# A change to a kernel

A Trainium2 kernel in raw Bass. Each change is traced through the code before it is run; then its result is given, and at the end why.

## The inputs

From the reference program:

~~~python
D_MODEL = 1024
BATCH = 1
SEQ = 256
DEPTH = 2
CTX_LEN = 256
GRID_W = 64
GLA_HEADS = 4
GLA_DK = 64
GLA_DV = 128
GLA_KW = GLA_HEADS * GLA_DK
GLA_VW = GLA_HEADS * GLA_DV
DECAY_RANK = 16
GATE_NORMALIZER = 16.0
CHUNK = 64
CONV_CH = D_MODEL - GLA_VW
CONV_K = 3
MIX_W = GLA_VW + CONV_CH
PROJ_SIZES = (GLA_KW, GLA_KW, GLA_VW, GLA_VW, DECAY_RANK, DECAY_RANK, CONV_CH, CONV_CH, CONV_CH)
PROJ_W = sum(PROJ_SIZES)
D_FF = 2816
N_EXPERTS = 8
TOP_K = 2
D_FF_EXPERT = 3584
N_DENSE = (DEPTH + 1) // 2
N_MOE = DEPTH // 2
EPS = 1e-6
kernel_name = "hybrid_gla_shortconv_moe_dit"
_drawn_inputs = setup_inputs
def setup_inputs(seed: int = 0) -> dict:
    key = jax.random.key(seed)
    ks = iter(jax.random.split(key, 32))
    nrm = lambda shape, scale: jax.random.normal(next(ks), shape, jnp.float32) * scale
    gain = lambda shape: 1.0 + nrm(shape, 0.02)
    d = D_MODEL
    return {
        "x": nrm((BATCH, SEQ, d), 1.0),
        "c": nrm((BATCH, d), 1.0),
        "ctx": nrm((BATCH, CTX_LEN, d), 1.0),
        "c_ctx": nrm((d,), 1.0),
        "w_mod": nrm((DEPTH, d, 6 * d), d ** -0.5),
        "b_mod": nrm((DEPTH, 6 * d), 0.02),
        "g_mix_pre": gain((DEPTH, d)),
        "g_mix_post": gain((DEPTH, d)),
        "w_in": nrm((DEPTH, d, PROJ_W), d ** -0.5),
        "w_decay": nrm((DEPTH, 2, DECAY_RANK, GLA_KW), DECAY_RANK ** -0.5),
        "b_decay": nrm((DEPTH, 2, GLA_KW), 0.5),
        "gla_norm": gain((DEPTH, GLA_DV)),
        "conv_w": nrm((DEPTH, CONV_K, CONV_CH), CONV_K ** -0.5),
        "w_out": nrm((DEPTH, MIX_W, d), MIX_W ** -0.5),
        "g_ffn_pre": gain((DEPTH, d)),
        "g_ffn_post": gain((DEPTH, d)),
        "w1": nrm((N_DENSE, d, D_FF), d ** -0.5),
        "w3": nrm((N_DENSE, d, D_FF), d ** -0.5),
        "w2": nrm((N_DENSE, D_FF, d), D_FF ** -0.5),
        "w_router": nrm((N_MOE, d, N_EXPERTS), d ** -0.5),
        "e_w1": nrm((N_MOE, N_EXPERTS, d, D_FF_EXPERT), d ** -0.5),
        "e_w3": nrm((N_MOE, N_EXPERTS, d, D_FF_EXPERT), d ** -0.5),
        "e_w2": nrm((N_MOE, N_EXPERTS, D_FF_EXPERT, d), D_FF_EXPERT ** -0.5),
    }
def setup_inputs(seed=0):
    import zlib
    import numpy as np
    out = dict(_drawn_inputs(seed))
    spreads = {}
    factors = {'gla_norm': 4.047}
    for name, (base, spread) in spreads.items():
        noise = np.random.default_rng([zlib.crc32(name.encode()), seed]).standard_normal(out[name].shape)
        drawn = base * np.exp(spread * noise) if base else spread * noise
        out[name] = __import__('jax').numpy.asarray(drawn.astype(out[name].dtype))
    for name, factor in factors.items():
        out[name] = (out[name] * factor).astype(out[name].dtype)
    return out
~~~

## The kernel

This version passes the check below. Parts that the changes do not touch are left out, as marked.

~~~python
from contextlib import ExitStack
import numpy as np
import concourse.bass as bass
from concourse import mybir
F32 = mybir.dt.float32
BF16 = mybir.dt.bfloat16
F32R = mybir.dt.float32r
I32 = mybir.dt.int32
U8 = mybir.dt.uint8
ALU = mybir.AluOpType
ACT = mybir.ActivationFunctionType
LOG_AND_EXP = "natural_log_exp_and_others"
AX_X = mybir.AxisListType.X
P = 128
D = 1024
KD = D // P
CTX, SEQ = 256, 256
TOK = CTX + SEQ
TT = SEQ // P
DEPTH = 2
HEADS, DK, DV = 4, 64, 128
RT = HEADS * DK // P
RANK = 16
CHUNK = 64
NCH = TOK // CHUNK
NG = TOK // P
GATE_NORM = 16.0
EPS = 1e-6
DFF = 2816
JF = DFF // P
NE = 8
DFE = 3584
JE = DFE // P
LEVELS = [32, 16, 8, 4, 2, 1]
COL = {"qk": 0, "v": 512, "g": 1024, "a": 1536, "B": 1568, "C": 2080, "h": 2592}
BM, GMP, GMO, GFP, GFO, BD, GN, CW, CC, CX = 0, 48, 56, 64, 72, 80, 84, 85, 97, 105
VROWS = 113
MODS = {"start": (0, 1, 2, 3), "keys": (9, 10, 11), "added": (0, 1, 2), "states": (3, 4, 5), "outputs": (6, 7, 8),
        "residual": (9, 10, 11)}
SLOTS = 5
CHUNKW = KD * 512
UNITS = 2 * JF
BLK = 512
NB = DFE // BLK
PIECES = 6
PIECE = 4 * BLK
ESLOTS = 2 * SLOTS
FEW = 64
STEPS = 2 * NB
def by_width(eng, chosen, few, mid, big):
    with eng.If(chosen < FEW + 1):
        few()
    with eng.Else():
        with eng.If(chosen < P + 1):
            mid()
        with eng.Else():
            big()
# ... lines 58 to 60 left out
    def use(name, bank, *chunks):
        uses.append((name, bank, chunks))
    def rot():
        turn[0] += 1
        return (turn[0] - 1) % 4
    def mods(layer, chunks, banks=None):
        at = [0]
        def nxt():
            at[0] += 1
            return rot() if banks is None else banks[(at[0] - 1) % len(banks)]
# ... lines 71 to 147 left out
def hybrid_backbone(nc, x, c, ctx_in, c_ctx, w_mod, b_mod, g_mix_pre, g_mix_post, w_in, w_decay, b_decay, gla_norm,
# ... lines 149 to 151 left out
    chunk_order, chunk_last = [], {}
# ... lines 153 to 167 left out
    with ExitStack() as stack:
        def sb(name, shape, dt=F32):
            return stack.enter_context(nc.sbuf_tensor(name, shape, dt))
        def sem(name):
            return stack.enter_context(nc.semaphore(name))
        def sb_twice(name, shape):
            with nc.sbuf_tensor(name + "_rounded", shape, F32R) as rounded:
                pass
            return sb(name, shape), rounded
        ring, ring_r = sb_twice("ring", [P, SLOTS * CHUNKW + 1024])
        xT = sb("xT", [P, KD, TOK])
        hT, x_low = sb_twice("hT", [P, KD, TOK])
        mixT, x_high = sb_twice("mixT", [P, KD, TOK])
        with nc.sbuf_tensor("below_rounded", [P, JF * TOK], F32):
            with nc.sbuf_tensor("work_rounded", [P, 14336 - JF * TOK], F32R) as work_r:
                pass
        work = sb("work", [P, 14336])
        sq = sb("sq", [P, 2, TOK])
        rs = sb("rs", [P, 2, TOK])
        tmp = sb("tmp", [P, 2, TOK])
        ident = sb("ident", [P, P])
        ones = sb("ones", [P, P])
        masks = sb("masks", [P, len(LEVELS), P], U8)
# ... lines 191 to 202 left out
        ps = [stack.enter_context(nc.psum_tensor(f"ps{i}", [P, 512], F32)) for i in range(8)]
        def part(at, *dims, of=work):
            n = int(np.prod(dims))
            a = of[:, at:at + n]
            if len(dims) == 2:
                a = a.rearrange("p (a b) -> p a b", a=dims[0])
            if len(dims) == 3:
                a = a.rearrange("p (a b c) -> p a b c", a=dims[0], b=dims[1])
            if len(dims) == 4:
                a = a.rearrange("p (a b c d) -> p a b c d", a=dims[0], b=dims[1], c=dims[2])
            return a
# ... lines 214 to 228 left out
        ff_high = part(1024, 2, TOK, of=work_r)
        ff_low = part(2048, 2, TOK, of=work_r)
        htok = part(0, TT, D)
        xsel = part(2048, 2, KD, P)
        xsel2 = part(4096, KD, P)
        yslot = part(5120, 2, D)
        swt = part(7168, 2, SEQ)
        swt_up = part(7680, SEQ)
        swt2 = part(7936, SEQ)
        selg = part(8192, 2, TT, 256)
        selw = part(9216, 2, TT, 256)
        yacc = part(10240, KD, SEQ)
        esg = part(12288, 2, BLK)
        slotno = part(13312, 256)
        before = part(13568, P)
        tie = part(13696, NE * NE)
        route = part(13760, 2, NE * NE)
        spare_words = mixT[:, :, :].rearrange("p a b -> p (a b)")
        hid = spare_words[:, 0:2 * BLK].rearrange("p (a n) -> p a n", a=2)
        eh = spare_words[:, 2 * BLK:4 * BLK].rearrange("p (a n) -> p a n", a=2)
        vrow = part(0, DEPTH, P)
        xrow = mixT[:, :, :].rearrange("p a b -> p (a b)").rearrange("p (t d) -> p t d", t=NG)
        iota_i = work[:, 1024:1024 + P].bitcast(I32)
        iota_j = work[:, 1152:1152 + P].bitcast(I32)
# ... lines 253 to 260 left out
        def slot(name, of=ring):
            i = chunk_at[name] % SLOTS
            return of[:, i * CHUNKW:(i + 1) * CHUNKW]
        tile_ready = sem("tile_ready")
# ... lines 265 to 301 left out
        consts2_done = sem("consts2_done")
        piece_in = [sem(f"piece_in{i}") for i in range(ESLOTS)]
        piece_free = [sem(f"piece_free{i}") for i in range(ESLOTS)]
        sel_ready = sem("sel_ready")
        gather_ready = sem("gather_ready")
        xsel_vector = sem("xsel_vector")
        xsel_scalar = sem("xsel_scalar")
        swt_ready = sem("swt_ready")
        swt_done = sem("swt_done")
        extra_ready = sem("extra_ready")
        extra_done = sem("extra_done")
        gu_ready = sem("gu_ready")
# ... lines 314 to 316 left out
        eh_ready = sem("eh_ready")
        y_ready = sem("y_ready")
# ... lines 319 to 341 left out
        def wait_tile(eng, name):
            eng.wait_ge(tile_ready, tile_at[name] + 1)
        def wait_drained(eng, name):
            eng.wait_ge(drained[bank_of[name]], nth_of[name] + 1)
        def drains(ins, name):
            ins.then_inc(drained[bank_of[name]], 1)
        def bank(name):
            return ps[bank_of[name]]
        def first_col(L):
            return 0 if L == 0 else CTX
        def unit_weights(u, of=ring):
            j = u // 2
            w = slot(("ff", j // 2), of).rearrange("p (w k n) -> p w k n", w=2, k=KD)
            return w[:, u % 2, :, (j % 2) * P:(j % 2 + 1) * P]
        def unit_tile(u):
            return ("ffu" if u % 2 else "ffg", u // 2)
        def piece(e, b, i):
            at_ = (e * NB + b) * PIECES + i
            return at_ % ESLOTS, at_ // ESLOTS
        def piece_words(e, b, i, of=ring):
            s = piece(e, b, i)[0]
            return of[:, s * PIECE:(s + 1) * PIECE]
        def wait_piece(eng, e, b, i):
            s, turn_ = piece(e, b, i)
            eng.wait_ge(piece_in[s], 16 * (turn_ + 1))
        free_count = [0] * ESLOTS
        freed_by = {}
        for e_ in range(NE):
            for b_ in range(NB):
                for i_ in range(PIECES):
                    s_ = piece(e_, b_, i_)[0]
                    if i_ == 3:
                        freed_by[e_, b_, i_] = (gu_ready, e_ * STEPS + 2 * b_ + 2)
                    elif i_ == 5 and b_ == NB - 1:
                        freed_by[e_, b_, i_] = (y_ready, STEPS * (e_ + 1))
                    else:
                        free_count[s_] += 1
                        freed_by[e_, b_, i_] = (piece_free[s_], free_count[s_])
        def frees(ins, e, b, i):
            if freed_by[e, b, i][0] is piece_free[piece(e, b, i)[0]]:
                ins.then_inc(piece_free[piece(e, b, i)[0]], 1)
        def wait_free(eng, at_):
            e, b, i = at_ // (NB * PIECES), at_ // PIECES % NB, at_ % PIECES
            eng.wait_ge(*freed_by[e, b, i])
        def rows(w, a, n):
            return w[:, a:a + n].rearrange("(k p) n -> p k n", p=P)
        @block.sync
        def _(sp):
            for t in range(NG):
                src = ctx_in[0] if t < 2 else x[0]
                sp.dma_start(xrow[:, t, :], src[(t % 2) * P:(t % 2 + 1) * P, :]).then_inc(rows_in, 16)
            sp.wait_ge(consts_in[0], 16 * 11)
            for i, ch in enumerate(chunk_order):
# ... lines 395 to 412 left out
                else:
                    k0 = 8 * ch[2]
                    nk = min(8, JF - k0)
                    src = rows(w2[0][k0 * P:(k0 + nk) * P], 512 * ch[1], 512)
                    sp.dma_start(d3[:, 0:nk], src).then_inc(full, 16)
            last_chunk = {i % SLOTS: ch for i, ch in enumerate(chunk_order)}
            for e in range(NE):
                for b in range(NB):
                    for i in range(PIECES):
                        s, turn_ = piece(e, b, i)
                        if turn_ == 0:
                            sp.wait_ge(tile_ready, chunk_last[last_chunk[s // 2]] + 1)
                        else:
                            wait_free(sp, (e * NB + b) * PIECES + i - ESLOTS)
                        dst = piece_words(e, b, i)
                        if i < 4:
                            k0 = 4 * (i // 2)
                            w = e_w3 if i % 2 else e_w1
                            sp.dma_start(dst.rearrange("p (k n) -> p k n", k=4),
                                         rows(w[0, e, k0 * P:(k0 + 4) * P], b * BLK, BLK)).then_inc(piece_in[s], 16)
                        else:
                            r0 = b * BLK + (i - 4) * 2 * P
                            sp.dma_start(dst.rearrange("p (k n) -> p k n", k=2),
                                         rows(e_w2[0, e, r0:r0 + 2 * P], 0, D)).then_inc(piece_in[s], 16)
            for i in range(4):
                wait_drained(sp, ("out", i))
                sp.dma_start(out[0, (i // 2) * P:(i // 2 + 1) * P, (i % 2) * 512:(i % 2 + 1) * 512],
                             osb[:, i // 2, (i % 2) * 512:(i % 2 + 1) * 512]).then_inc(stored, 16)
            sp.wait_ge(stored, 64)
        @block.gpsimd
        def _(pool):
# ... lines 444 to 453 left out
        def _(pe):
            at = [0]
            def begin(name, ahead=0):
                assert tile_at[name] == at[0] + ahead, name
                if nth_of[name]:
                    pe.wait_ge(drained[bank_of[name]], nth_of[name])
                return bank(name)
            def end(ins):
                ins.then_inc(tile_ready, 1)
                at[0] += 1
            def weights(ch, **dims):
                pe.wait_ge(chunk_in[chunk_at[ch] % SLOTS], chunk_value[ch])
                if not dims:
                    dims = {"k": KD}
                names = " ".join(dims)
                return slot(ch).rearrange(f"p ({names} n) -> p {names} n", **dims)
# ... lines 470 to 482 left out
            def square_sum(name, tiles, n):
                for k in range(tiles):
                    add_square(name, k, tiles, n)
# ... lines 486 to 494 left out
            def mod_cols(layer, i):
                acc = begin(("mcol", layer, i))
                wait_drained(pe, ("mrow", layer, i))
                for m in range(4):
                    ins = pe.transpose(acc[:, m * P:(m + 1) * P], mrow[:, m * P:(m + 1) * P], ident[:])
                end(ins)
            def mods(layer, chunks):
                for n, i in enumerate(chunks):
                    mod_rows(layer, i)
                    if n:
                        mod_cols(layer, chunks[n - 1])
                mod_cols(layer, chunks[-1])
# ... lines 507 to 513 left out
            def product(acc, w_high_, w_low_, x_high_, x_low_, first, last):
                pe.matmul(acc, w_high_, x_high_, start=first, stop=False)
                pe.matmul(acc, w_high_, x_low_, start=False, stop=False)
                return pe.matmul(acc, w_low_, x_high_, start=False, stop=last)
            def vectors(L):
                pe.wait_ge(consts_in[L], 16 * 11)
                acc = begin(("vec", L))
                end(pe.transpose(acc[:, 0:VROWS], vrow[0:VROWS, L, :], ident[0:VROWS, 0:VROWS]))
# ... lines 522 to 732 left out
            def turn_weights(e):
                for t in range(TT):
                    ins = pe.transpose(ps[7][:, t * P:(t + 1) * P], selw[:, e % 2, t, 0:P], ident[:])
                ins.then_inc(swt_ready, 1)
            def next_gather(e, half):
                if e + 1 < NE:
                    pe.wait_ge(sel_ready, 4 * (e + 2))
                    gather(e + 1, half)
            def add_slots(e, y, w, tiles):
                for i in range(4):
                    acc = ps[(2, 3, 6, 7)[i]]
                    if i == 3 and e + 1 < NE:
                        pe.wait_ge(swt_done, e + 2)
                    for mi in range(2):
                        m = 2 * i + mi
                        for s in range(tiles):
                            ins = pe.matmul(acc[:, mi * SEQ:(mi + 1) * SEQ], y(s, m), w(s, m),
                                            start=(s == 0), stop=(s == tiles - 1))
                    ins.then_inc(sum_ready, 1)
            def few(e):
                H = FEW
                x = xsel[:, e % 2]
                pe.sem_inc(extra_ready, 3)
                def hidden(b, half):
                    acc = ps[2 + b % 2]
                    if half == 0 and b >= 2:
                        pe.wait_ge(hid_ready, e * STEPS + 2 * (b - 2) + 2)
                    for w in range(2):
                        wait_piece(pe, e, b, 2 * half + w)
                    for kk in range(4):
                        k = 4 * half + kk
                        for w in range(2):
                            ins = pe.matmul(acc[H * w:H * w + H, :], x[:, k, 0:H],
                                            piece_words(e, b, 2 * half + w)[:, kk * BLK:(kk + 1) * BLK],
                                            start=(k == 0), stop=(k == KD - 1), skip_group_check=True)
                            if kk == 3:
                                frees(ins, e, b, 2 * half + w)
                    if half == 1:
                        ins.then_inc(gu_ready, 2)
                def turn(b):
                    pe.wait_ge(hid_ready, e * STEPS + 2 * b + 2)
                    if b >= 2:
                        pe.wait_ge(eh_ready, e * STEPS + 2 * (b - 2) + 2)
                    for q in range(2):
                        ins = pe.transpose(ps[6 + b % 2][:, q * P:(q + 1) * P],
                                           hid[:, b % 2, q * P:(q + 1) * P], ident[:])
                    ins.then_inc(turn_ready, 2)
                def down(b):
                    pe.wait_ge(eh_ready, e * STEPS + 2 * b + 2)
                    for i in range(2):
                        wait_piece(pe, e, b, 4 + i)
                        for jj in range(2):
                            j = 2 * i + jj
                            for half in range(2):
                                o = jj * D + half * BLK
                                ins = pe.matmul(ps[0][H * half:H * half + H, :],
                                                eh[:, b % 2, ((j % 2) * 2 + j // 2) * H:][:, 0:H],
                                                piece_words(e, b, 4 + i)[:, o:o + BLK],
                                                start=(b == 0 and j == 0), stop=(b == NB - 1 and j == 3),
                                                skip_group_check=True)
                        frees(ins, e, b, 4 + i)
                    return ins
# ... lines 795 to 814 left out
                add_slots(e, lambda s, m: yslot[H * (m // 4):H * (m // 4) + H, 0, (m % 4) * P:(m % 4 + 1) * P],
                          lambda s, m: swt_up[H:2 * H, :] if m // 4 else swt[0:H, e % 2, :], 1)
            def mid(e):
                x = xsel[:, e % 2]
                pe.sem_inc(extra_ready, 3)
                def hidden(b, half):
                    if half == 0 and b >= 2:
                        pe.wait_ge(hid_ready, e * STEPS + 2 * (b - 2) + 2)
                    for w in range(2):
                        acc = ps[2 + 2 * (b % 2) + w]
                        wait_piece(pe, e, b, 2 * half + w)
                        for kk in range(4):
                            k = 4 * half + kk
                            ins = pe.matmul(acc[:], x[:, k, :],
                                            piece_words(e, b, 2 * half + w)[:, kk * BLK:(kk + 1) * BLK],
                                            start=(k == 0), stop=(k == KD - 1), skip_group_check=True)
                        frees(ins, e, b, 2 * half + w)
                    if half == 1:
                        ins.then_inc(gu_ready, 2)
                def turn(b):
                    pe.wait_ge(hid_ready, e * STEPS + 2 * b + 2)
                    if b >= 2:
                        pe.wait_ge(eh_ready, e * STEPS + 2 * (b - 2) + 2)
                    for j in range(4):
                        ins = pe.transpose(ps[6 + b % 2][:, j * P:(j + 1) * P], hid[:, b % 2, j * P:(j + 1) * P],
                                           ident[:])
                    ins.then_inc(turn_ready, 2)
                def down(b):
                    pe.wait_ge(eh_ready, e * STEPS + 2 * b + 2)
                    for i in range(2):
                        wait_piece(pe, e, b, 4 + i)
                        for jj in range(2):
                            j = 2 * i + jj
                            for half in range(2):
                                o = jj * D + half * BLK
                                ins = pe.matmul(ps[half][:], eh[:, b % 2, j * P:(j + 1) * P],
                                                piece_words(e, b, 4 + i)[:, o:o + BLK],
                                                start=(b == 0 and j == 0), stop=(b == NB - 1 and j == 3),
                                                skip_group_check=True)
                        frees(ins, e, b, 4 + i)
                    return ins
                pe.wait_ge(xsel_vector, e + 1)
                pe.wait_ge(xsel_scalar, e + 1)
                if e:
                    pe.wait_ge(sum_done, 4 * e)
                for b in range(NB):
                    hidden(b, 0)
                    if b:
                        turn(b - 1)
                    hidden(b, 1)
                    if b < NB - 1 and b:
                        down(b - 1)
                next_gather(e, 0)
                turn(NB - 1)
                down(NB - 2)
                down(NB - 1).then_inc(y_ready, STEPS)
                next_gather(e, 1)
                if e + 1 < NE:
                    turn_weights(e + 1)
                pe.wait_ge(y_vector, STEPS * (e + 1))
                pe.wait_ge(y_scalar, STEPS * (e + 1))
                add_slots(e, lambda s, m: yslot[:, 0, m * P:(m + 1) * P], lambda s, m: swt[:, e % 2, :], 1)
            def big(e):
                pe.wait_ge(xsel_vector, e + 1)
                pe.wait_ge(xsel_scalar, e + 1)
                if e:
                    pe.wait_ge(sum_done, 4 * e)
# ... lines 882 to 893 left out
                for b in range(NB):
                    if b:
                        pe.wait_ge(hid_ready, e * STEPS + 2 * b)
                        pe.wait_ge(eh_ready, e * STEPS + 2 * b)
                    for s in range(2):
                        x = xsel2 if s else xsel[:, e % 2]
                        for w in range(2):
                            for half in range(2):
                                wait_piece(pe, e, b, 2 * half + w)
# ... lines 903 to 958 left out
        def _(act):
# ... lines 960 to 975 left out
            def step(ins):
                steps[0] += 1
                ins.then_inc(astep, 1)
                return steps[0]
# ... lines 980 to 995 left out
            def take_vectors(L):
                wait_tile(act, ("vec", L))
                drains(act.copy(vecs[:, L, :], bank(("vec", L))[:, 0:VROWS]), ("vec", L))
# ... lines 999 to 1068 left out
                wait_tile(act, ("P", L, len(LEVELS), 3))
# ... lines 1070 to 1123 left out
            act.wait_ge(route_ready, 1)
            def take_gather(e):
                act.wait_ge(gather_ready, 2 * e + 2)
                act.copy(xsel[:, e % 2, 4:8, :], ps[5][:].rearrange("p (m t) -> p m t", m=4)).then_inc(xsel_scalar, 1)
            def few(e):
                H = FEW
                for b in range(NB):
                    act.wait_ge(gu_ready, e * STEPS + 2 * b + 2)
                    if b >= 2:
                        act.wait_ge(hid_ready, e * STEPS + 2 * (b - 2) + 2)
                    act.activation(esg[H:2 * H, b % 2, :], ps[2 + b % 2][0:H, :], ACT.Silu).then_inc(esg_ready, 2)
                    act.wait_ge(turn_ready, e * STEPS + 2 * b + 2)
                    act.copy(eh[:, b % 2, 0:256], ps[6 + b % 2][:, 0:256]).then_inc(eh_ready, 2)
                act.wait_ge(y_ready, STEPS * (e + 1))
                act.copy(yslot[0:H, 0, 0:512], ps[0][0:H, :]).then_inc(y_scalar, STEPS)
                if e + 1 < NE:
                    take_gather(e + 1)
            def mid(e):
                for b in range(NB):
                    act.wait_ge(gu_ready, e * STEPS + 2 * b + 2)
                    if b >= 2:
                        act.wait_ge(hid_ready, e * STEPS + 2 * (b - 2) + 2)
                    act.activation(esg[:, b % 2, :], ps[2 + 2 * (b % 2)][:], ACT.Silu).then_inc(esg_ready, 2)
                    act.wait_ge(turn_ready, e * STEPS + 2 * b + 2)
                    act.copy(eh[:, b % 2, :], ps[6 + b % 2][:]).then_inc(eh_ready, 2)
                act.wait_ge(y_ready, STEPS * (e + 1))
                act.copy(yslot[:, 0, 0:512], ps[0][:]).then_inc(y_scalar, STEPS)
                if e + 1 < NE:
                    take_gather(e + 1)
            def big(e):
                for b in range(NB):
                    for s in range(2):
                        act.wait_ge(gu_ready, e * STEPS + 2 * b + s + 1)
                        if b:
                            act.wait_ge(hid_ready, e * STEPS + 2 * (b - 1) + s + 1)
                        act.activation(esg[:, s, :], ps[2 + 2 * s][:], ACT.Silu).then_inc(esg_ready, 1)
                    for s in range(2):
                        act.wait_ge(turn_ready, e * STEPS + 2 * b + s + 1)
                        act.copy(eh[:, s, :], ps[6 + s][:]).then_inc(eh_ready, 1)
                act.sem_inc(y_scalar, STEPS)
                if e + 1 < NE:
                    take_gather(e + 1)
# ... lines 1166 to 1175 left out
        def _(dve):
            steps = [0]
            n_rs = [0]
            def step(ins):
                steps[0] += 1
                ins.then_inc(vstep, 1)
                return steps[0]
            def wait_step(n=None):
                dve.wait_ge(vstep, steps[0] if n is None else n)
# ... lines 1185 to 1203 left out
            def high_part(dst, src):
                return dve.tensor_copy(dst, src)
            def low_part(dst, src, high):
                return dve.tensor_tensor(dst, src, high, ALU.subtract)
# ... lines 1208 to 1323 left out
                def halves(a, half):
                    return a.rearrange("p r (n two h) -> p r n two h", two=2, h=half)
# ... lines 1326 to 1333 left out
                        wait_tile(dve, ("P", L, s - 1, 3))
# ... lines 1335 to 1397 left out
                wait_tile(dve, ("P", L, len(LEVELS) - 1, 3))
# ... lines 1399 to 1542 left out
            def select(e):
                if e >= 2:
                    dve.wait_ge(sum_done, 4 * (e - 1))
                for t in range(TT):
                    one_hot = place[:, t, e:e + 1]
                    dve.tensor_scalar(selg[:, e % 2, t, :], slotno, one_hot, None,
                                      ALU.is_equal).then_inc(sel_ready, 1)
                    dve.tensor_scalar(selw[:, e % 2, t, :], slotno, one_hot, share[:, t, e:e + 1],
                                      ALU.is_equal, ALU.mult).then_inc(sel_ready, 1)
            def take_gather(e):
                dve.wait_ge(gather_ready, 2 * e + 1)
                dve.tensor_copy(xsel[:, e % 2, 0:4, :],
                                ps[4][:].rearrange("p (m t) -> p m t", m=4)).then_inc(xsel_vector, 1)
            def take_weights(e):
                dve.wait_ge(swt_ready, e + 1)
                dve.tensor_copy(swt[:, e % 2, :], ps[7][:, 0:SEQ]).then_inc(swt_done, 1)
            def add_slots(e):
                for i in range(4):
                    acc = ps[(2, 3, 6, 7)[i]]
                    dve.wait_ge(sum_ready, 4 * e + i + 1)
                    dve.tensor_tensor(yacc[:, 2 * i:2 * i + 2, :], yacc[:, 2 * i:2 * i + 2, :],
                                      acc[:].rearrange("p (m t) -> p m t", m=2), ALU.add).then_inc(sum_done, 1)
            def few(e):
                H = FEW
                dve.sem_inc(extra_done, 3)
                dve.wait_ge(swt_done, e + 1)
                dve.tensor_copy(swt_up[H:2 * H, :], swt[0:H, e % 2, :])
                for b in range(NB):
                    dve.wait_ge(esg_ready, e * STEPS + 2 * b + 2)
                    if b >= 2:
                        dve.wait_ge(turn_ready, e * STEPS + 2 * (b - 2) + 2)
                    for q in range(2):
                        cols = slice(q * 256, (q + 1) * 256)
                        dve.tensor_tensor(hid[H * q:H * q + H, b % 2, 0:256], esg[H:2 * H, b % 2, cols],
                                          ps[2 + b % 2][H:2 * H, cols], ALU.mult).then_inc(hid_ready, 1)
                    if b == 1 and e + 1 < NE:
                        select(e + 1)
                if e + 1 < NE:
                    take_gather(e + 1)
                dve.wait_ge(y_ready, STEPS * (e + 1))
                dve.tensor_copy(yslot[H:2 * H, 0, 0:512], ps[0][H:2 * H, :]).then_inc(y_vector, STEPS)
                if e + 1 < NE:
                    take_weights(e + 1)
                add_slots(e)
            def mid(e):
                dve.sem_inc(extra_done, 3)
                for b in range(NB):
                    dve.wait_ge(esg_ready, e * STEPS + 2 * b + 2)
                    if b >= 2:
                        dve.wait_ge(turn_ready, e * STEPS + 2 * (b - 2) + 2)
                    dve.tensor_tensor(hid[:, b % 2, :], esg[:, b % 2, :], ps[3 + 2 * (b % 2)][:],
                                      ALU.mult).then_inc(hid_ready, 2)
                    if b == 1 and e + 1 < NE:
                        select(e + 1)
                if e + 1 < NE:
                    take_gather(e + 1)
                dve.wait_ge(y_ready, STEPS * (e + 1))
                dve.tensor_copy(yslot[:, 0, 512:1024], ps[1][:]).then_inc(y_vector, STEPS)
                if e + 1 < NE:
                    take_weights(e + 1)
                add_slots(e)
            def big(e):
                for half in range(2):
                    dve.wait_ge(extra_ready, 3 * e + half + 1)
                    dve.tensor_copy(xsel2[:, 4 * half:4 * half + 4, :],
                                    ps[4 + half][:].rearrange("p (m t) -> p m t", m=4)).then_inc(extra_done, 1)
                dve.wait_ge(extra_ready, 3 * e + 3)
                dve.tensor_copy(swt2, ps[7][:, 0:SEQ]).then_inc(extra_done, 1)
                for b in range(NB):
                    for s in range(2):
                        dve.wait_ge(esg_ready, e * STEPS + 2 * b + s + 1)
                        if b:
                            dve.wait_ge(turn_ready, e * STEPS + 2 * (b - 1) + s + 1)
                        dve.tensor_tensor(hid[:, s, :], esg[:, s, :], ps[3 + 2 * s][:],
                                          ALU.mult).then_inc(hid_ready, 1)
                    for s in range(2):
                        dve.wait_ge(y_ready, e * STEPS + 2 * b + s + 1)
                        if b:
                            dve.wait_ge(y_vector, e * STEPS + 2 * (b - 1) + s + 1)
                        for half in range(2):
                            y = yslot[:, s, half * 512:(half + 1) * 512]
                            if b == 0:
                                ins = dve.tensor_copy(y, ps[half][:])
                            else:
                                ins = dve.tensor_tensor(y, y, ps[half][:], ALU.add)
                        ins.then_inc(y_vector, 1)
                    if b < NB - 1:
                        dve.sem_inc(piece_free[piece(e, b, 5)[0]], 1)
                    if b == 1 and e + 1 < NE:
                        select(e + 1)
                if e + 1 < NE:
                    take_gather(e + 1)
                    take_weights(e + 1)
                add_slots(e)
# ... lines 1637 to 1647 left out
_INS = ["x", "c", "ctx", "c_ctx", "w_mod", "b_mod", "g_mix_pre", "g_mix_post", "w_in", "w_decay", "b_decay",
        "gla_norm", "conv_w", "w_out", "g_ffn_pre", "g_ffn_post", "w1", "w3", "w2", "w_router",
        "e_w1", "e_w3", "e_w2"]
def kernel(**inputs):
# ... lines 1652 to 1655 left out
    for name in _INS:
        a = np.ascontiguousarray(inputs[name])
        arrays[f"in_{name}"] = a
        args.append(nc.dram_tensor(f"in_{name}", a.shape, mybir.dt.from_np(a.dtype), kind="ExternalInput").ap())
    args.append(nc.dram_tensor("out_0", (1, SEQ, D), F32, kind="ExternalOutput").ap())
# ... lines 1661 to 1664 left out
~~~

## The check

Each version is built for the chip and then run in the instruction-level simulator with its race detector on. The run must end, and the outputs must be finite and agree with the reference within bounds. A version can fail by a data race, a semaphore race, a deadlock, NaN or inf, wrong values, a read of memory that it has not written, or a refusal by the build. The simulator fills memory that was never written with NaN and refuses most reads of bytes that still belong to an earlier tile.

## Change 1, to the kernel above

~~~diff
--- before.py
+++ after.py
@@ -46,6 +46,12 @@
 PIECE = 4 * BLK
 ESLOTS = 2 * SLOTS
 FEW = 64
+GATE_UP = [(b, i) for b in range(NB) for i in range(4)]
+ORDER = sum([GATE_UP[4 * b:4 * b + 4] + [(b - 1, 4), (b - 1, 5)] * (b > 0) for b in range(NB)], [])
+ORDER += [(NB - 1, 4), (NB - 1, 5)]
+PLACE = {piece: n for n, piece in enumerate(ORDER)}
+PER = len(ORDER)
+HIGHS = 3
 STEPS = 2 * NB
 def by_width(eng, chosen, few, mid, big):
     with eng.If(chosen < FEW + 1):
@@ -182,9 +188,8 @@
             with nc.sbuf_tensor("work_rounded", [P, 14336 - JF * TOK], F32R) as work_r:
                 pass
         work = sb("work", [P, 14336])
-        sq = sb("sq", [P, 2, TOK])
-        rs = sb("rs", [P, 2, TOK])
-        tmp = sb("tmp", [P, 2, TOK])
+        norms, norms_r = sb_twice("norms", [P, 6, TOK])
+        sq, rs, tmp = norms[:, 0:2, :], norms[:, 2:4, :], norms[:, 4:6, :]
         ident = sb("ident", [P, P])
         ones = sb("ones", [P, P])
         masks = sb("masks", [P, len(LEVELS), P], U8)
@@ -229,16 +234,18 @@
         ff_high = part(1024, 2, TOK, of=work_r)
         ff_low = part(2048, 2, TOK, of=work_r)
         htok = part(0, TT, D)
-        xsel = part(2048, 2, KD, P)
-        xsel2 = part(4096, KD, P)
+        xsel = part(2048, KD, P)
+        xsel_high = part(0, KD, P, of=work_r)
+        xsel_low = part(1024, KD, P, of=work_r)
+        xsel2 = part(JF * TOK + 1024, KD, P)
         yslot = part(5120, 2, D)
         swt = part(7168, 2, SEQ)
         swt_up = part(7680, SEQ)
         swt2 = part(7936, SEQ)
         selg = part(8192, 2, TT, 256)
         selw = part(9216, 2, TT, 256)
-        yacc = part(10240, KD, SEQ)
-        esg = part(12288, 2, BLK)
+        yacc = part(3072, KD, SEQ)
+        esg = part(10240, 2, BLK)
         slotno = part(13312, 256)
         before = part(13568, P)
         tie = part(13696, NE * NE)
@@ -246,6 +253,11 @@
         spare_words = mixT[:, :, :].rearrange("p a b -> p (a b)")
         hid = spare_words[:, 0:2 * BLK].rearrange("p (a n) -> p a n", a=2)
         eh = spare_words[:, 2 * BLK:4 * BLK].rearrange("p (a n) -> p a n", a=2)
+        rounded_words = x_high[:, :, :].rearrange("p a b -> p (a b)")
+        eh_high = rounded_words[:, 2 * BLK:4 * BLK].rearrange("p (a n) -> p a n", a=2)
+        eh_low = rounded_words[:, 4 * BLK:6 * BLK].rearrange("p (a n) -> p a n", a=2)
+        highs = [x_low[:, 0:4, :].rearrange("p a b -> p (a b)"), x_low[:, 4:8, :].rearrange("p a b -> p (a b)"),
+                 norms_r[:, 2:6, :].rearrange("p a b -> p (a b)")]
         vrow = part(0, DEPTH, P)
         xrow = mixT[:, :, :].rearrange("p a b -> p (a b)").rearrange("p (t d) -> p t d", t=NG)
         iota_i = work[:, 1024:1024 + P].bitcast(I32)
@@ -302,10 +314,15 @@
         consts2_done = sem("consts2_done")
         piece_in = [sem(f"piece_in{i}") for i in range(ESLOTS)]
         piece_free = [sem(f"piece_free{i}") for i in range(ESLOTS)]
+        high_ready = sem("high_ready")
+        high_used = sem("high_used")
+        low_ready = sem("low_ready")
+        eh_low_ready = sem("eh_low_ready")
         sel_ready = sem("sel_ready")
         gather_ready = sem("gather_ready")
         xsel_vector = sem("xsel_vector")
         xsel_scalar = sem("xsel_scalar")
+        xsel_high_ready = sem("xsel_high_ready")
         swt_ready = sem("swt_ready")
         swt_done = sem("swt_done")
         extra_ready = sem("extra_ready")
@@ -356,7 +373,7 @@
         def unit_tile(u):
             return ("ffu" if u % 2 else "ffg", u // 2)
         def piece(e, b, i):
-            at_ = (e * NB + b) * PIECES + i
+            at_ = e * PER + PLACE[b, i]
             return at_ % ESLOTS, at_ // ESLOTS
         def piece_words(e, b, i, of=ring):
             s = piece(e, b, i)[0]
@@ -367,22 +384,20 @@
         free_count = [0] * ESLOTS
         freed_by = {}
         for e_ in range(NE):
-            for b_ in range(NB):
-                for i_ in range(PIECES):
-                    s_ = piece(e_, b_, i_)[0]
-                    if i_ == 3:
-                        freed_by[e_, b_, i_] = (gu_ready, e_ * STEPS + 2 * b_ + 2)
-                    elif i_ == 5 and b_ == NB - 1:
-                        freed_by[e_, b_, i_] = (y_ready, STEPS * (e_ + 1))
-                    else:
-                        free_count[s_] += 1
-                        freed_by[e_, b_, i_] = (piece_free[s_], free_count[s_])
+            for b_, i_ in ORDER:
+                s_ = piece(e_, b_, i_)[0]
+                if i_ == 3:
+                    freed_by[e_, b_, i_] = (gu_ready, e_ * STEPS + 2 * b_ + 2)
+                elif i_ == 5 and b_ == NB - 1:
+                    freed_by[e_, b_, i_] = (y_ready, STEPS * (e_ + 1))
+                else:
+                    free_count[s_] += 1
+                    freed_by[e_, b_, i_] = (piece_free[s_], free_count[s_])
         def frees(ins, e, b, i):
             if freed_by[e, b, i][0] is piece_free[piece(e, b, i)[0]]:
                 ins.then_inc(piece_free[piece(e, b, i)[0]], 1)
         def wait_free(eng, at_):
-            e, b, i = at_ // (NB * PIECES), at_ // PIECES % NB, at_ % PIECES
-            eng.wait_ge(*freed_by[e, b, i])
+            eng.wait_ge(*freed_by[(at_ // PER, *ORDER[at_ % PER])])
         def rows(w, a, n):
             return w[:, a:a + n].rearrange("(k p) n -> p k n", p=P)
         @block.sync
@@ -417,23 +432,22 @@
                     sp.dma_start(d3[:, 0:nk], src).then_inc(full, 16)
             last_chunk = {i % SLOTS: ch for i, ch in enumerate(chunk_order)}
             for e in range(NE):
-                for b in range(NB):
-                    for i in range(PIECES):
-                        s, turn_ = piece(e, b, i)
-                        if turn_ == 0:
-                            sp.wait_ge(tile_ready, chunk_last[last_chunk[s // 2]] + 1)
-                        else:
-                            wait_free(sp, (e * NB + b) * PIECES + i - ESLOTS)
-                        dst = piece_words(e, b, i)
-                        if i < 4:
-                            k0 = 4 * (i // 2)
-                            w = e_w3 if i % 2 else e_w1
-                            sp.dma_start(dst.rearrange("p (k n) -> p k n", k=4),
-                                         rows(w[0, e, k0 * P:(k0 + 4) * P], b * BLK, BLK)).then_inc(piece_in[s], 16)
-                        else:
-                            r0 = b * BLK + (i - 4) * 2 * P
-                            sp.dma_start(dst.rearrange("p (k n) -> p k n", k=2),
-                                         rows(e_w2[0, e, r0:r0 + 2 * P], 0, D)).then_inc(piece_in[s], 16)
+                for b, i in ORDER:
+                    s, turn_ = piece(e, b, i)
+                    if turn_ == 0:
+                        sp.wait_ge(tile_ready, chunk_last[last_chunk[s // 2]] + 1)
+                    else:
+                        wait_free(sp, e * PER + PLACE[b, i] - ESLOTS)
+                    dst = piece_words(e, b, i)
+                    if i < 4:
+                        k0 = 4 * (i // 2)
+                        w = e_w3 if i % 2 else e_w1
+                        sp.dma_start(dst.rearrange("p (k n) -> p k n", k=4),
+                                     rows(w[0, e, k0 * P:(k0 + 4) * P], b * BLK, BLK)).then_inc(piece_in[s], 16)
+                    else:
+                        r0 = b * BLK + (i - 4) * 2 * P
+                        sp.dma_start(dst.rearrange("p (k n) -> p k n", k=2),
+                                     rows(e_w2[0, e, r0:r0 + 2 * P], 0, D)).then_inc(piece_in[s], 16)
             for i in range(4):
                 wait_drained(sp, ("out", i))
                 sp.dma_start(out[0, (i // 2) * P:(i // 2 + 1) * P, (i % 2) * 512:(i % 2 + 1) * 512],
@@ -751,8 +765,9 @@
                     ins.then_inc(sum_ready, 1)
             def few(e):
                 H = FEW
-                x = xsel[:, e % 2]
+                x = xsel
                 pe.sem_inc(extra_ready, 3)
+                pe.sem_inc(high_used, PER)
                 def hidden(b, half):
                     acc = ps[2 + b % 2]
                     if half == 0 and b >= 2:
@@ -815,43 +830,52 @@
                 add_slots(e, lambda s, m: yslot[H * (m // 4):H * (m // 4) + H, 0, (m % 4) * P:(m % 4 + 1) * P],
                           lambda s, m: swt_up[H:2 * H, :] if m // 4 else swt[0:H, e % 2, :], 1)
             def mid(e):
-                x = xsel[:, e % 2]
                 pe.sem_inc(extra_ready, 3)
+                def piece_product(b, i, outs, high, low, first, last):
+                    n = e * PER + PLACE[b, i]
+                    w_high_ = highs[n % HIGHS]
+                    w_low_ = piece_words(e, b, i, ring_r)
+                    pe.wait_ge(high_ready, n + 1)
+                    for q in range(4):
+                        cols = slice(q * BLK, (q + 1) * BLK)
+                        pe.matmul(outs[q], high[q], w_high_[:, cols], start=q < first, stop=False,
+                                  skip_group_check=True)
+                        ins = pe.matmul(outs[q], low[q], w_high_[:, cols], start=False, stop=False,
+                                        skip_group_check=True)
+                    ins.then_inc(high_used, 1)
+                    pe.wait_ge(low_ready, n + 1)
+                    for q in range(4):
+                        ins = pe.matmul(outs[q], high[q], w_low_[:, q * BLK:(q + 1) * BLK], start=False,
+                                        stop=q >= 4 - last, skip_group_check=True)
+                    frees(ins, e, b, i)
+                    return ins
                 def hidden(b, half):
                     if half == 0 and b >= 2:
                         pe.wait_ge(hid_ready, e * STEPS + 2 * (b - 2) + 2)
                     for w in range(2):
-                        acc = ps[2 + 2 * (b % 2) + w]
-                        wait_piece(pe, e, b, 2 * half + w)
-                        for kk in range(4):
-                            k = 4 * half + kk
-                            ins = pe.matmul(acc[:], x[:, k, :],
-                                            piece_words(e, b, 2 * half + w)[:, kk * BLK:(kk + 1) * BLK],
-                                            start=(k == 0), stop=(k == KD - 1), skip_group_check=True)
-                        frees(ins, e, b, 2 * half + w)
+                        ks = [4 * half + kk for kk in range(4)]
+                        ins = piece_product(b, 2 * half + w, [ps[2 + 2 * (b % 2) + w][:]] * 4,
+                                            [xsel_high[:, k, :] for k in ks], [xsel_low[:, k, :] for k in ks],
+                                            1 if half == 0 else 0, 1 if half == 1 else 0)
                     if half == 1:
                         ins.then_inc(gu_ready, 2)
                 def turn(b):
                     pe.wait_ge(hid_ready, e * STEPS + 2 * b + 2)
                     if b >= 2:
-                        pe.wait_ge(eh_ready, e * STEPS + 2 * (b - 2) + 2)
+                        pe.wait_ge(eh_low_ready, e * STEPS + 2 * (b - 2) + 2)
                     for j in range(4):
                         ins = pe.transpose(ps[6 + b % 2][:, j * P:(j + 1) * P], hid[:, b % 2, j * P:(j + 1) * P],
                                            ident[:])
                     ins.then_inc(turn_ready, 2)
                 def down(b):
                     pe.wait_ge(eh_ready, e * STEPS + 2 * b + 2)
+                    pe.wait_ge(eh_low_ready, e * STEPS + 2 * b + 2)
                     for i in range(2):
-                        wait_piece(pe, e, b, 4 + i)
-                        for jj in range(2):
-                            j = 2 * i + jj
-                            for half in range(2):
-                                o = jj * D + half * BLK
-                                ins = pe.matmul(ps[half][:], eh[:, b % 2, j * P:(j + 1) * P],
-                                                piece_words(e, b, 4 + i)[:, o:o + BLK],
-                                                start=(b == 0 and j == 0), stop=(b == NB - 1 and j == 3),
-                                                skip_group_check=True)
-                        frees(ins, e, b, 4 + i)
+                        js = [2 * i + q // 2 for q in range(4)]
+                        ins = piece_product(b, 4 + i, [ps[q % 2][:] for q in range(4)],
+                                            [eh_high[:, b % 2, j * P:(j + 1) * P] for j in js],
+                                            [eh_low[:, b % 2, j * P:(j + 1) * P] for j in js],
+                                            2 if b == 0 and i == 0 else 0, 2 if b == NB - 1 and i == 1 else 0)
                     return ins
                 pe.wait_ge(xsel_vector, e + 1)
                 pe.wait_ge(xsel_scalar, e + 1)
@@ -875,6 +899,7 @@
                 pe.wait_ge(y_scalar, STEPS * (e + 1))
                 add_slots(e, lambda s, m: yslot[:, 0, m * P:(m + 1) * P], lambda s, m: swt[:, e % 2, :], 1)
             def big(e):
+                pe.sem_inc(high_used, PER)
                 pe.wait_ge(xsel_vector, e + 1)
                 pe.wait_ge(xsel_scalar, e + 1)
                 if e:
@@ -896,7 +921,7 @@
                         pe.wait_ge(hid_ready, e * STEPS + 2 * b)
                         pe.wait_ge(eh_ready, e * STEPS + 2 * b)
                     for s in range(2):
-                        x = xsel2 if s else xsel[:, e % 2]
+                        x = xsel2 if s else xsel
                         for w in range(2):
                             for half in range(2):
                                 wait_piece(pe, e, b, 2 * half + w)
@@ -1124,9 +1149,12 @@
             act.wait_ge(route_ready, 1)
             def take_gather(e):
                 act.wait_ge(gather_ready, 2 * e + 2)
-                act.copy(xsel[:, e % 2, 4:8, :], ps[5][:].rearrange("p (m t) -> p m t", m=4)).then_inc(xsel_scalar, 1)
+                src = ps[5][:].rearrange("p (m t) -> p m t", m=4)
+                act.copy(xsel_high[:, 4:8, :], src).then_inc(xsel_high_ready, 1)
+                act.copy(xsel[:, 4:8, :], src).then_inc(xsel_scalar, 1)
             def few(e):
                 H = FEW
+                act.sem_inc(high_ready, PER)
                 for b in range(NB):
                     act.wait_ge(gu_ready, e * STEPS + 2 * b + 2)
                     if b >= 2:
@@ -1139,18 +1167,37 @@
                 if e + 1 < NE:
                     take_gather(e + 1)
             def mid(e):
-                for b in range(NB):
+                def split(n):
+                    if n < PER:
+                        b, i = ORDER[n]
+                        at_ = e * PER + n
+                        wait_piece(act, e, b, i)
+                        if at_ >= HIGHS:
+                            act.wait_ge(high_used, at_ - HIGHS + 1)
+                            act.wait_ge(low_ready, at_ - HIGHS + 1)
+                        act.copy(highs[at_ % HIGHS], piece_words(e, b, i)).then_inc(high_ready, 1)
+                def gate(b):
                     act.wait_ge(gu_ready, e * STEPS + 2 * b + 2)
                     if b >= 2:
                         act.wait_ge(hid_ready, e * STEPS + 2 * (b - 2) + 2)
                     act.activation(esg[:, b % 2, :], ps[2 + 2 * (b % 2)][:], ACT.Silu).then_inc(esg_ready, 2)
+                def turned(b):
                     act.wait_ge(turn_ready, e * STEPS + 2 * b + 2)
-                    act.copy(eh[:, b % 2, :], ps[6 + b % 2][:]).then_inc(eh_ready, 2)
+                    act.copy(eh_high[:, b % 2, :], ps[6 + b % 2][:]).then_inc(eh_ready, 2)
+                for n in range(PER + 2):
+                    split(n)
+                    used = ORDER[n - 2] if n >= 2 else None
+                    if used is not None and used[1] == 3:
+                        gate(used[0])
+                    if used is not None and used[1] == 1 and used[0]:
+                        turned(used[0] - 1)
+                turned(NB - 1)
                 act.wait_ge(y_ready, STEPS * (e + 1))
                 act.copy(yslot[:, 0, 0:512], ps[0][:]).then_inc(y_scalar, STEPS)
                 if e + 1 < NE:
                     take_gather(e + 1)
             def big(e):
+                act.sem_inc(high_ready, PER)
                 for b in range(NB):
                     for s in range(2):
                         act.wait_ge(gu_ready, e * STEPS + 2 * b + s + 1)
@@ -1551,8 +1598,14 @@
                                       ALU.is_equal, ALU.mult).then_inc(sel_ready, 1)
             def take_gather(e):
                 dve.wait_ge(gather_ready, 2 * e + 1)
-                dve.tensor_copy(xsel[:, e % 2, 0:4, :],
-                                ps[4][:].rearrange("p (m t) -> p m t", m=4)).then_inc(xsel_vector, 1)
+                src = ps[4][:].rearrange("p (m t) -> p m t", m=4)
+                dve.tensor_copy(xsel_high[:, 0:4, :], src).then_inc(xsel_high_ready, 1)
+                dve.tensor_copy(xsel[:, 0:4, :], src)
+                dve.wait_ge(xsel_high_ready, 2 * e + 2)
+                dve.wait_ge(xsel_scalar, e + 1)
+                low_part(xsel_low[:, 0:4, :], src, xsel_high[:, 0:4, :].bitcast(F32))
+                low_part(xsel_low[:, 4:8, :], ps[5][:].rearrange("p (m t) -> p m t", m=4),
+                         xsel_high[:, 4:8, :].bitcast(F32)).then_inc(xsel_vector, 1)
             def take_weights(e):
                 dve.wait_ge(swt_ready, e + 1)
                 dve.tensor_copy(swt[:, e % 2, :], ps[7][:, 0:SEQ]).then_inc(swt_done, 1)
@@ -1565,6 +1618,8 @@
             def few(e):
                 H = FEW
                 dve.sem_inc(extra_done, 3)
+                dve.sem_inc(low_ready, PER)
+                dve.sem_inc(eh_low_ready, STEPS)
                 dve.wait_ge(swt_done, e + 1)
                 dve.tensor_copy(swt_up[H:2 * H, :], swt[0:H, e % 2, :])
                 for b in range(NB):
@@ -1586,22 +1641,42 @@
                 add_slots(e)
             def mid(e):
                 dve.sem_inc(extra_done, 3)
-                for b in range(NB):
+                def split(n):
+                    if n < PER:
+                        b, i = ORDER[n]
+                        at_ = e * PER + n
+                        dve.wait_ge(high_ready, at_ + 1)
+                        low_part(piece_words(e, b, i, ring_r), piece_words(e, b, i),
+                                 highs[at_ % HIGHS].bitcast(F32)).then_inc(low_ready, 1)
+                def gate(b):
                     dve.wait_ge(esg_ready, e * STEPS + 2 * b + 2)
                     if b >= 2:
                         dve.wait_ge(turn_ready, e * STEPS + 2 * (b - 2) + 2)
                     dve.tensor_tensor(hid[:, b % 2, :], esg[:, b % 2, :], ps[3 + 2 * (b % 2)][:],
                                       ALU.mult).then_inc(hid_ready, 2)
-                    if b == 1 and e + 1 < NE:
+                def turned(b):
+                    dve.wait_ge(eh_ready, e * STEPS + 2 * b + 2)
+                    low_part(eh_low[:, b % 2, :], ps[6 + b % 2][:],
+                             eh_high[:, b % 2, :].bitcast(F32)).then_inc(eh_low_ready, 2)
+                for n in range(PER + 2):
+                    split(n)
+                    used = ORDER[n - 2] if n >= 2 else None
+                    if used is not None and used[1] == 3:
+                        gate(used[0])
+                    if used == (2, 0) and e + 1 < NE:
                         select(e + 1)
-                if e + 1 < NE:
-                    take_gather(e + 1)
+                    if used is not None and used[1] == 1 and used[0]:
+                        turned(used[0] - 1)
+                turned(NB - 1)
                 dve.wait_ge(y_ready, STEPS * (e + 1))
                 dve.tensor_copy(yslot[:, 0, 512:1024], ps[1][:]).then_inc(y_vector, STEPS)
                 if e + 1 < NE:
+                    take_gather(e + 1)
                     take_weights(e + 1)
                 add_slots(e)
             def big(e):
+                dve.sem_inc(low_ready, PER)
+                dve.sem_inc(eh_low_ready, STEPS)
                 for half in range(2):
                     dve.wait_ge(extra_ready, 3 * e + half + 1)
                     dve.tensor_copy(xsel2[:, 4 * half:4 * half + 4, :],
~~~

### Trace

1. Hunks in order.
   - Constants: `ORDER`, `PLACE`, `PER`, `HIGHS`.
   - `norms` with its F32R alias replaces `sq`, `rs`, `tmp`.
   - Work map: `xsel` is now single; `xsel_high`, `xsel_low` are new; `xsel2`, `yacc`, `esg` move.
   - `eh_high`, `eh_low` lie over `mixT`; `highs` lies over `hT` and `norms`.
   - Five semaphores are added.
   - `piece`, `freed_by`, `wait_free` and the DMA loop follow `ORDER`.
   - PE: `few` and `big` add PER to `high_used`; `mid` uses three rounded products.
   - ACT: `take_gather` writes two copies; `mid` makes the high parts.
   - DVE: `take_gather` makes low parts; `mid` makes low weights and moves `take_gather` behind `y_ready`.

2. Addresses. `work_r` starts at 22*512 = 11264 and holds 3072 words. `xsel_high` is work 11264 to 12288 and `xsel_low` 12288 to 13312, where `slotno` begins. `esg` is 10240 to 11264, after `selw` ends at 10240. `xsel` is 2048 to 3072, `yacc` 3072 to 5120, `yslot` from 5120. Only `xsel2` and `xsel_low` share words. `big` writes `xsel2` on DVE after DVE wrote `xsel_low`, and no printed line of `big` reads `xsel_low`. Total space is unchanged: `norms` is the same 6*512 words.

3. Aliases. Each `highs` entry is 4*512 = 2048 words = PIECE. `eh_high` is `mixT` words 1024 to 2048 (the old `eh`), `eh_low` 2048 to 3072, `hid` 0 to 1024. First ACT write of `highs[0]` comes without a wait at `at_` 0: could `hT` still be read? The gather uses `htok`, and the call of `take_gather(0)` is in left-out lines. The initialisation of `yacc` is left out too; neither is guessed at.

4. `ORDER`. Positions 0-3 are (0,0..3), 4-7 (1,0..3), 8-9 (0,4),(0,5), 10-13 (2,0..3), 34-37 (6,0..3), 38-41 (5,4),(5,5),(6,4),(6,5). PER = 42, the same number of pieces as before. PE in `mid` runs `hidden(b,0)`, `turn(b-1)`, `hidden(b,1)`, `down(b-1)`, and at the end `down(5)`, `down(6)`: the same order. `big` needs (0,4) while (1,0..3) sit loaded: positions 0 to 9 fit ten slots. (1,4) at 14 needs position 4, (1,0), freed, which the b = 1 hidden work precedes. No cycle among the printed lines.

5. Splitting. ACT `split(n)` waits `piece_in`, writes `highs`, increments `high_ready`. DVE waits `high_ready` ≥ n+1, so its in-place write over `ring_r` follows both the DMA and ACT's read. PE waits `high_ready` then `low_ready`. Reuse: ACT for position 3 waits `high_used` ≥ 1 and `low_ready` ≥ 1, so both readers of `highs[0]` are done. At position 42 it waits for 40 of each, covering position 39, whose slot 39 % 3 = 0 matches. After `few`, the bulk `sem_inc` of 42 supplies the count.

6. Could that bulk `pe.sem_inc` overtake earlier counted matmuls? The Trainium skill's PSUM page says a sequencer increment is no completion signal. PE waits `y_vector` for the prior expert, which follows `y_ready` on its last `down`, so all 42 earlier increments have landed. DVE and ACT likewise pass `y_ready` before a later `few`.

7. Deadlock by hand in `mid`. At n = 5 both ACT and DVE have split 0-5, then gate(0) needs PE pieces 0-3: available. At n = 7 ACT needs `high_used` ≥ 5; position 4 needs nothing later. Then `turned(0)` needs `turn(0)`, which needs positions 4, 5 and `hid_ready` 2 from DVE's gate at n = 5: present. At n = 11 ACT needs `high_used` ≥ 9, position 8, in `down(0)`; that needs `eh_ready` and `eh_low_ready` 2, both from n = 7.

8. Last trips. n = 37 does `turned(5)`, n = 39 gate(6). Split 41 needs `high_used` ≥ 39, position 38 in `down(5)`, behind `next_gather` and `turn(6)`. `select(e+1)` ran at n = 12 and hid(6) is made at n = 39, so PE reaches it. Then `turned(6)` feeds `down(6)`. It drains.

9. Matmul flags. Hidden: `first` = 1 starts q = 0 only, and the second product of q = 0 has start False; stop falls on q = 3 of i = 2 or 3. Down: outs are banks 0, 1, 0, 1, `first` = 2 starts each bank once; column q*512 equals the old `jj*D + half*BLK`. `gu_ready`, `y_ready` and `high_used` sit on separate instructions. Moving and stationary are both F32R, as in `product`, and the high and low writers are ACT and DVE through F32R names.

10. Banks. `turned(b)`: DVE reads ps[6+b%2] after `eh_ready`, so not beside ACT. The next transpose there waits `eh_low_ready` for b-2. ps[4], ps[5] receive the next gather after `turn(5)` waited `hid_ready` for b = 5, which follows both readers. `turn_weights` on ps[7] follows `down(5)`, which waited `eh_low_ready(5)`. ps[6] reuse follows `down(6)`. Clean.

11. `eh_high` reuse: `turned(6)` follows `turn(6)`, which PE issues after `down(4)`, the last reader of half 0. The tensor engine page states that matmuls complete in program order, so `turn_ready` covers it.

12. `take_gather`. DVE copies, then waits `xsel_high_ready` 2e+2 and `xsel_scalar` e+1. Both engines increment the first: could another increment meet the wait? ACT's next needs the next gather, which in `mid` PE issues after `xsel_vector` e+1, given after that wait. ps[5] is read by DVE only after both ACT reads. The wait also closes DVE's read of its own fresh `xsel_high`.

13. Single `xsel`. In `mid` both engines write after `y_ready`. In `few`, DVE still calls `take_gather` before `y_ready`, gated by `gather_ready` 2e+3; the PE tail of `few` is partly left out, so whether all hidden matmuls precede that gather is not shown. DVE there now also waits for ACT, which waits `y_ready`. By that point DVE has made all `hid`, so `down` needs only ACT; whether gather half 1 precedes the `y_vector` wait is unseen, but in `mid` it does.

14. Values: w = high + low and x = high + low, with only low*low dropped, as in `product`. `used == (2, 0)` runs `select` once per expert, and `swt` and `yslot` keep their handshakes.

15. Weighing: no printed fault. The riskiest new access is DVE's in-place low write over `ring_r` beside ACT and PE; `dve.wait_ge(high_ready, at_ + 1)` and `pe.wait_ge(low_ready, n + 1)` close it. Remaining doubt is the unseen tail of `few` and the start of `yacc`. The forecast is a pass.

Verdict before the run: it passes the check (chance of passing: 79 in 100).

### Result

The version passed the check. It also gave the right result on a Trainium2 chip.

## Why change 1 passed

A near version failed with a data race:

~~~text
RaceCondition: Single-core race (core 0)
WRITE(hT_rounded) without proper synchronization with prior op READ(hT_rounded) which is DVE instruction #847, but this WRITE is only synchronized with DVE instructions through #845.
Prior Instruction I-22552 : DVE TensorTensor wait:S[high_ready]>=1 out=[dt.float32r@ring_rounded_set:[[21504, 128], [1, 2048]]] in=[dt.float32@ring_set:[[21504, 128], [1, 2048]], dt.float32@hT_rounded_set:[[4096, 128], [1, 2048]]] op=AluOpType.subtract  update:S[low_ready]++1
[cut]
~~~

From that version to this one:

~~~diff
--- before.py
+++ after.py
@@ -1175,4 +1175,5 @@
                         if at_ >= HIGHS:
                             act.wait_ge(high_used, at_ - HIGHS + 1)
+                            act.wait_ge(low_ready, at_ - HIGHS + 1)
                         act.copy(highs[at_ % HIGHS], piece_words(e, b, i)).then_inc(high_ready, 1)
                 def gate(b):
~~~

The place most easily broken is reuse of the three `highs` buffers. ACT fills one; PE and DVE both read it. PE's `high_used` increment sits on the last matmul that reads the high part, before `pe.wait_ge(low_ready, n + 1)`. So `high_used` at n+1 shows only that PE has finished with the buffer. It does not show that DVE's `low_part` for n has read it. At position 3, `highs[at_ % HIGHS]` is `highs[0]` again and `high_used` ≥ 1 is not enough. `act.wait_ge(low_ready, at_ - HIGHS + 1)` asks for DVE's increment too.

The near version differs by that line alone. Its message names the DVE subtract waiting `S[high_ready]>=1`, which is position 0, reading 2048 words of `hT_rounded`, the alias behind `highs[0]`. The later WRITE to `hT_rounded` is synchronised with DVE only through #845, while the read is #847. The part of the message that is printed does not name the writer. The only printed write through `highs` is ACT's copy, and its first return to `highs[0]` is at position 3.

The rule, from the code and the message: a write must be ordered behind every reader, and an increment on a compute instruction covers its own engine's reads up to that instruction and what that engine had waited for before, not another engine's reads that it had not waited for. The full version passed, and also gave the right result on a chip.

The trace in hindsight. The forecast was right. Step 5 decided it: position 3 waits for both `high_used` and `low_ready`, "so both readers of `highs[0]` are done". Step 15 ranked the in-place `ring_r` write as riskiest, while the near version broke at the `highs` reuse.

Step 2 is false in "Only `xsel2` and `xsel_low` share words": `ff_high`, at `work_r` 1024 to 2048, is work 12288 to 13312 as well, and `ff_low` covers 13312 to 14336, over `slotno`. Step 3 is false in "comes without a wait at `at_` 0": `wait_piece(act, e, b, i)` precedes the copy.

Steps 3 and 13 left open the first `take_gather`, the start of `yacc` and the tail of `few`; the pass settles them only for paths the check ran.

To carry over. When a change makes one engine refill a rotating buffer that two others read, check that its wait covers each reader's own completion, and look at whether one reader raises its semaphore before it waits for the other.
